# A change to a kernel

A Trainium2 kernel in Tile. Each change is traced through the code before it is run; then its result is given, and at the end why.

## The inputs

From the reference program:

~~~python
D_MODEL = 1024
BATCH = 1
SEQ = 1024
DEPTH = 1
N_M = 4
HD_M = 128
MW = N_M * HD_M
MLSTM_CHUNK = 128
CONV_W = 5
N_A = 4
HD_A = 64
AW = N_A * 2 * HD_A
D_MIX = MW + AW
Q_BLOCK = 128
REL_BUCKETS = 32
REL_MAX_DIST = 128
D_FF = 4 * D_MODEL
EPS = 1e-6
C_QK_M = 0
C_V_M = 2 * MW
C_O_M = 3 * MW
C_G = 4 * MW
C_Q_A = C_G + 4 * N_M
C_K_A = C_Q_A + AW
C_V_A = C_K_A + AW
D_IN = C_V_A + AW
kernel_name = 'hybrid_mlstm_diffattn_block'
_drawn_inputs = setup_inputs
def setup_inputs(seed: int = 0) -> dict:
    key = jax.random.key(seed)
    ks = jax.random.split(key, 20)
    f32 = jnp.float32
    nrm = lambda k, s, sc: jax.random.normal(k, s, f32) * sc
    forget_base = jnp.array([0.0, 1.0, 0.0, 1.0], f32)[:, None] * jnp.linspace(3.0, 6.0, N_M, dtype=f32)[None, :]
    return {
        'x': nrm(ks[0], (BATCH, SEQ, D_MODEL), 1.0),
        'norm1_g': 1.0 + nrm(ks[1], (DEPTH, D_MODEL), 0.02),
        'w_in': nrm(ks[2], (DEPTH, D_MODEL, D_IN), D_MODEL ** -0.5),
        'conv_w': nrm(ks[3], (DEPTH, CONV_W, 2 * MW), CONV_W ** -0.5),
        'conv_b': nrm(ks[4], (DEPTH, 2 * MW), 0.01),
        'gate_b': forget_base[None] + nrm(ks[5], (DEPTH, 4, N_M), 0.1),
        'mlstm_norm_g': 1.0 + nrm(ks[6], (DEPTH, MW), 0.02),
        'q_norm_g': 1.0 + nrm(ks[7], (DEPTH, HD_A), 0.02),
        'k_norm_g': 1.0 + nrm(ks[8], (DEPTH, HD_A), 0.02),
        'lambdas': nrm(ks[9], (DEPTH, 4, HD_A), 0.1),
        'diff_norm_g': 1.0 + nrm(ks[10], (DEPTH, AW), 0.02),
        'rel_bias': nrm(ks[11], (REL_BUCKETS, N_A), 0.5),
        'w_out': nrm(ks[12], (DEPTH, D_MIX, D_MODEL), D_MIX ** -0.5),
        'norm2_g': 1.0 + nrm(ks[13], (DEPTH, D_MODEL), 0.02),
        'w_ff1': nrm(ks[14], (DEPTH, D_MODEL, D_FF), D_MODEL ** -0.5),
        'w_ff2': nrm(ks[15], (DEPTH, D_FF, D_MODEL), D_FF ** -0.5),
    }
def setup_inputs(seed=0):
    import zlib
    import numpy as np
    out = dict(_drawn_inputs(seed))
    spreads = {}
    factors = {'conv_b': 8.0,
     'mlstm_norm_g': 7.942,
     'q_norm_g': 5.437,
     'k_norm_g': 5.831,
     'lambdas': 5.165,
     'diff_norm_g': 5.466,
     'norm2_g': 3.322}
    for name, (base, spread) in spreads.items():
        noise = np.random.default_rng([zlib.crc32(name.encode()), seed]).standard_normal(out[name].shape)
        drawn = base * np.exp(spread * noise) if base else spread * noise
        out[name] = __import__('jax').numpy.asarray(drawn.astype(out[name].dtype))
    for name, factor in factors.items():
        out[name] = (out[name] * factor).astype(out[name].dtype)
    return out
~~~

## The kernel

This version passes the check below. Parts that the changes do not touch are left out, as marked.

~~~python
import heapq
import math
from contextlib import ExitStack, nullcontext
import concourse.bass as bass
import concourse.tile as tile
from concourse import mybir
from concourse._compat import with_exitstack
from concourse.masks import make_identity
F32 = mybir.dt.float32
F32R = mybir.dt.float32r
AF = mybir.ActivationFunctionType
ALU = mybir.AluOpType
PSUM = bass.MemoryType.PSUM
P = 128
S = 1024
D = 1024
KT = D // P
NC = S // P
NH = 4
HB = 512
# ... lines 21 to 26 left out
NTOE = 1408
V_G1 = 0
V_CW = 8
V_CB = 48
V_MG = 56
V_DG = 60
V_G2 = 64
V_QG = 72
V_KG = 73
V_GI = 74
V_GF = 75
# ... lines 38 to 43 stand in the diff
    const = ctx.enter_context(tc.tile_pool(reuse_waits="tile", name="const", bufs=1))
    m_dram = tc.dram_tile([64, P], F32, name="m_dram")
    sc_dram = tc.dram_tile([64, P], F32, name="sc_dram")
    dec_dram = tc.dram_tile([64, 1], F32, name="dec_dram")
    bt_dram = tc.dram_tile([NH, 2048], F32, name="bt_dram")
    r_dram = tc.dram_tile([NC, P], F32, name="r_dram")
    vm_dram = tc.dram_tile([NC, P, 512], F32, name="vm_dram")
    va_dram = tc.dram_tile([NC, P, 512], F32, name="va_dram")
    k_dram = [[tc.dram_tile([P, 2, HB], F32, name=f"k_dram{h}{g}") for g in range(2)] for h in range(NH)]
    q_dram = [[tc.dram_tile([P, 2, HB], F32, name=f"q_dram{h}{g}") for g in range(2)] for h in range(NH)]
    mf_dram = [[tc.dram_tile([P, HB], F32, name=f"mf_dram{h}{g}") for g in range(2)] for h in range(NH)]
    y_dram = [[tc.dram_tile([P, HB], F32, name=f"y_dram{l}{n}") for n in range(KT)] for l in range(2)]
    x_dram = [tc.dram_tile([P, HB], F32, name=f"x_dram{c}") for c in range(N_FIRST)]
    g_dram = [[tc.dram_tile([2, P, HB], F32, name=f"g_dram{i}_{j}") for j in range(N_PAIR // 2)] for i in range(7)]
# ... lines 58 to 62 left out
    vecs = const.tile([P, V_LM], F32, name="vecs")
    def vcol(i, n=1):
        return vecs[:, i : i + n]
# ... lines 66 to 73 left out
    def parameters():
        nc.vector.tensor_scalar(mg, vcol(V_MG, 4), 0.5 * math.sqrt(P), None, op0=ALU.mult)
        nc.vector.tensor_scalar(dg, vcol(V_DG, 4), math.sqrt(P) * (1.0 - LAM_INIT), None, op0=ALU.mult)
        nc.vector.tensor_scalar(g2, vcol(V_G2, 8), math.sqrt(D), None, op0=ALU.mult)
        nc.vector.tensor_scalar(nqk, vcol(V_QG), vcol(V_KG), -8.0, op0=ALU.mult, op1=ALU.mult)
        for i in range(2):
            l = lam[:, 128 * i : 128 * i + 64]
            nc.vector.tensor_tensor_reduce(
                l, l, lam[:, 128 * i + 64 : 128 * i + 128], 1.0, 0.0, ALU.mult, ALU.add, lms[:, i : i + 1]
# ... lines 83 to 91 left out
    apool = actx.enter_context(tc.tile_pool(reuse_waits="tile", name="apool", bufs=1))
    hhi = [apool.tile([P, S], F32R, name=f"hhi{k}") for k in range(KT)]
    hlo = [apool.tile([P, S], F32R, name=f"hlo{k}") for k in range(KT)]
    rb = apool.tile([P, S], F32, name="rb")
    rcol = apool.tile([P, NC], F32, name="rcol")
    latest = [None]
    copied, earlier = [None], []
    def act(*args, **kw):
        copied[0] = nc.scalar.activation(*args, **kw).ins
    def issued():
        i = earlier[-4] if len(earlier) >= 4 else None
        return tc.issue_after(i) if i is not None else nullcontext()
    loaded = [None]
    def mm3(out, ahi, alo, bhi, blo, start, stop):
        nc.tensor.matmul(out, ahi, bhi, start=start, stop=False)
        nc.tensor.matmul(out, ahi, blo, start=False, stop=False)
        latest[0] = nc.tensor.matmul(out, alo, bhi, start=False, stop=stop).ins
    w2ctx, wctx = ExitStack(), ExitStack()
    wraw = w2ctx.enter_context(tc.tile_pool(reuse_waits="tile", name="wraw", bufs=1))
    for i in range(2):
        wraw.tile([P, 1056], F32, tag="raw", name=f"raw_first{i}", bufs=2)
    wraw.tile([P, 56], F32, name="between")
    wpools, wsize = [], (2176, 2176, 2176, 2048, 2176)
    for name, slots, ctx2 in (("wpool2", (0, 1), w2ctx), ("wpool3", (2, 3, 4), wctx)):
        wpools.append(ctx2.enter_context(tc.tile_pool(reuse_waits="tile", name=name, bufs=1)))
        for i in slots:
            wpools[-1].tile([P, wsize[i]], F32R, tag=f"w{i}", name=f"w_first{i}")
    wturn = [0]
    def w_both(i, name, n=1024):
        w = wpools[0 if i < 2 else 1].tile([P, wsize[i]], F32R, tag=f"w{i}", name=f"w_{name}")
        return w[:, 0:n], w[:, n : 2 * n]
    def w_tiles(name, n=1024):
        i = wturn[0] % (5 if len(wpools) == 2 else 2)
        wturn[0] += 1
        raw = wraw.tile([P, 1056], F32, tag="raw", name=f"raw_{name}", bufs=2)
        return *w_both(i, name, n), raw
    def wstage(name, lo_eng, n=1024):
        hi, lo, raw = w_tiles(name, n)
        def load(src, at, n):
            sl = slice(at, at + n)
            nc.sync.dma_start(raw[:, sl], src[:, sl])
            with issued():
                nc.scalar.activation(hi[:, sl], raw[:, sl], AF.Copy)
            lo_eng.tensor_tensor(lo[:, sl], raw[:, sl], hi[:, sl].bitcast(F32), op=ALU.subtract)
        return hi, lo, load
    def wsplit(src, name, lo_eng=None, n=1024):
        hi, lo, load = wstage(name, lo_eng or nc.gpsimd, n)
        load(src, 0, n)
        return hi[:, 0:n], lo[:, 0:n]
    gctx = ExitStack()
    gp = gctx.enter_context(tc.tile_pool(reuse_waits="tile", name="gates", bufs=1, side="right"))
    kgctx = ExitStack()
    kgp = kgctx.enter_context(tc.tile_pool(reuse_waits="tile", name="kgp", bufs=1, side="right"))
    sctx = ExitStack()
    stp = sctx.enter_context(tc.tile_pool(reuse_waits="tile", name="start", bufs=1, side="right"))
    order = ExitStack()
    order.enter_context(tc.manual_schedule())
    zs = [kgp.tile([P, 4, HB], F32, tag="z0", name="z0"), None]
    with tc.tile_pool(reuse_waits="tile", name="ps0", bufs=1, space=PSUM) as ps0:
        lam = stp.tile([P, 256], F32, name="lam")
        total = stp.tile([P, NC], F32, name="total")
        rpad = stp.tile([P, 32], F32, name="rpad")
# ... lines 154 to 178 stand in the diff
        hs = [hs[:, j] for j in range(4)]
        kt = [wraw.tile([P, 1056], F32, tag="raw", name=f"raw_k{i}", bufs=2) for i in range(2)]
        kr = [kt[j // 2][:, (j % 2) * HB : (j % 2 + 1) * HB] for j in range(4)]
        k1 = wpools[1].tile([P, wsize[4]], F32, tag="w4", name="raw_k1")
# ... lines 183 to 210 stand in the diff
        A12 = [parts_of(4 + j, H1) for j in range(4)]
# ... lines 212 to 381 stand in the diff
        def row_turn():
            nc.vector.tensor_copy(rpad[:, 0:NC], rcol)
            nc.vector.transpose(rrow, rpad)
# ... lines 385 to 411 stand in the diff
    psctxA = ExitStack()
    psA = psctxA.enter_context(tc.tile_pool(reuse_waits="tile", name="psA", bufs=2, space=PSUM))
    pending = []
    rate = [1, 1]
    def step():
        rate[1] += rate[0]
        n = int(rate[1])
        rate[1] -= n
        with tc.issue_after(latest[0]):
            while n > 0 and pending:
# ... lines 422 to 426 left out
    def drain():
        while pending:
# ... lines 429 to 440 left out
    def when(t, f, *args):
        heapq.heappush(table, (t + moved.get(len(made), 0.0), len(made), f, args))
        made.append(t)
    def tick():
        clock[0] += 1
        while table and table[0][0] < clock[0]:
            _, _, f, args = heapq.heappop(table)
            f(*args)
    def proj(src, name):
        earlier.append(copied[0])
        whi, wlo = wsplit(src, name)
        p = psA.tile([P, S], F32, tag="pj", name=f"pj_{name}")
        for half in range(2):
            sl = slice(half * HB, (half + 1) * HB)
            for k in range(KT):
                kk = slice(k * P, (k + 1) * P)
                mm3(p[:, sl], whi[:, kk], wlo[:, kk], hhi[k][:, sl], hlo[k][:, sl], k == 0, k == KT - 1)
# ... lines 458 to 460 left out
    def head_norm(pool, src, z, t, name):
        zt = z
        nc.scalar.activation(zt.rearrange("p (a b) -> p a b", a=src.shape[1]), src, AF.Copy, scale=rcol[:, t : t + 1])
# ... lines 464 to 466 left out
        nc.vector.tensor_reduce(ss, sq, axis=mybir.AxisListType.X, op=ALU.add)
        last = nc.vector.tensor_scalar(ss, ss, 64 * EPS, None, op0=ALU.add)
        rsqrt(ss, ss, 8)
        with tc.issue_after(last.ins):
            norm_end()
        z8 = zt.rearrange("p (a b) -> p a b", b=64)
        ends.append(lambda: nc.vector.tensor_tensor(z8, z8, ss[:, :, None].to_broadcast([P, 8, 64]), op=ALU.mult))
# ... lines 474 to 477 left out
    def head_turn(pool, tag, bufs, z, g, is_q):
        dst = q_dram if is_q else k_dram
# ... lines 480 to 484 left out
        for h in range(NH):
# ... lines 486 to 488 left out
            tags = tag.split()
            zz = pool.tile([P, 2, HB], F32, tag=tags[h % len(tags)], name=f"zz{is_q}{g}{h}", bufs=bufs).bitcast(F32R)
            if is_q:
                pr = p.rearrange("p (b t) -> p b t", t=P)[:, :, ::-1]
                zv = zz.rearrange("p i (b t) -> p i b t", t=P)
                act(zv[:, 0], pr, AF.Copy, scale=nqk)
                nc.vector.scalar_tensor_tensor(
                    zv[:, 1], pr, nqk, zv[:, 0].bitcast(F32), op0=ALU.mult, op1=ALU.subtract
                )
            else:
                act(zz[:, 0], p, AF.Copy)
                nc.vector.tensor_tensor(zz[:, 1], p, zz[:, 0].bitcast(F32), op=ALU.subtract)
            nc.scalar.dma_start(dst[h][g], zz.bitcast(F32))
# ... lines 502 to 504 left out
    def distance_bias():
# ... lines 506 to 509 left out
        for b, first, end in _buckets():
            nc.vector.tensor_scalar(
                bt[:, first:end], rt[:, b : b + 1].to_broadcast([NH, end - first]), -1.0, None, op0=ALU.mult
            )
        nc.scalar.dma_start(bt_dram, bt)
    def key_norm(t):
        zt = zs[t // 4][:, t % 4]
        sq = kgp.tile([P, 8, 64], F32, tag="zsq", name=f"zsqk{t}", bufs=2)
        nc.scalar.activation(sq.rearrange("p a b -> p (a b)"), zt, AF.Square, scale=rcol[:, t : t + 1])
# ... lines 519 to 525 left out
        def end():
# ... lines 527 to 539 left out
        nc.scalar.activation(w, w, AF.Exp, scale=-1.0)
# ... lines 541 to 566 left out
        for (rows, _), at in zip(dirs, (P - 1, 0)):
# ... lines 568 to 607 left out
        for (rows, _), at in zip(dirs, (P - 1, 0)):
# ... lines 609 to 620 left out
        for i, (src, dst) in enumerate(((u, ucol), (ws, wcol), (fl, fcol))):
# ... lines 622 to 625 left out
    kgp2 = zz2ctx.enter_context(tc.tile_pool(reuse_waits="tile", name="kgp2", bufs=1, side="right"))
# ... lines 627 to 629 left out
    zs.append(kgp2.tile([P, 4, HB], F32, name="z2"))
    z1 = gp.tile([P, 4, HB], F32, tag="z1", name="z1")
# ... lines 632 to 634 left out
    for t in range(NC):
        if t < NC - 1:
# ... lines 637 to 642 left out
            for n, (k, a, j) in enumerate((k, a, j) for k, a in blocks for j in range(2)):
                tt = slice(a * P, (a + 1) * P)
                hi, lo, _ = wqg[k // 2]
# ... lines 646 to 673 left out
    mpool = mpctx.enter_context(tc.tile_pool(reuse_waits="tile", name="mpool", bufs=1, side="right"))
# ... lines 675 to 692 left out
    W, PJ = {}, {4: pj0}
# ... lines 694 to 699 left out
    W[0], W[1] = ahead[1], ahead[2]
    def w_room(x):
        W[x] = w_tiles(f"c{x}" if x < 8 else f"va{x - 8}")
        nc.sync.dma_start(W[x][2][:, 0:1024], w_c[x] if x < 8 else w_va[x - 8])
    def w_hi(x):
        hi, _, raw = W[x]
        act(hi[:, 0:1024], raw[:, 0:1024], AF.Copy)
    def w_lo(x):
        hi, lo, raw = W[x]
        nc.gpsimd.tensor_tensor(lo[:, 0:1024], raw[:, 0:1024], hi[:, 0:1024].bitcast(F32), op=ALU.subtract)
    late = 0
    for t, x in need:
# ... lines 712 to 715 left out
        first = t + max(x - 8, 0) - 0.6
# ... lines 717 to 719 left out
    def g_room(h):
        raw = wraw.tile([P, 1056], F32, tag="raw", name=f"raw_o{h}", bufs=2)
        hi, lo = w_both(h, f"o{h}")
        gate_w[h][0] = hi, lo, raw
        nc.sync.dma_start(raw[:, 0:1024], w_c[8 + h])
    def g_hi(h):
        hi, _, raw = gate_w[h][0]
        act(hi[:, 0:1024], raw[:, 0:1024], AF.Copy)
    def g_lo(h):
        hi, lo, raw = gate_w[h][0]
# ... lines 730 to 756 left out
        def values():
            V["va"] = va = mpool.tile([P, NC, 129], F32, tag="va", name=f"va{h}", bufs=2)
            nc.gpsimd.memset(va[:, :, 128:129], 1.0)
            nc.sync.dma_start(va[:, :, 0:128], vm_dram[:, :, h * P : (h + 1) * P].rearrange("c p v -> p c v"))
        def load(g):
            V["e", g] = mpool.tile([P, 2, HB], F32, tag="e", name=f"e{h}{g}", bufs=2)
            V["qs", g] = mpool.tile([P, 2, HB], F32, tag="qs", name=f"qs{h}{g}", bufs=2)
            for src, dst in ((m_dram, V["e", g]), (sc_dram, V["qs", g])):
                nc.sync.dma_start(
                    dst,
                    bass.AP(
                        tensor=src.tensor, offset=src.offset + (h * 8 + 4 * g) * P,
                        ap=[[0, P], [32 * P, 2], [1, HB]],
                    ),
                )
# ... lines 772 to 789 left out
            V["kt", g] = kt = mpool.tile([P, 2, HB], F32, tag="ktw", name=f"kt{h}{g}", bufs=2)
# ... lines 791 to 831 left out
        def scaled(g):
            qs = V["qs", g]
            nc.vector.tensor_tensor(
                qs, q[0][:, None, g * HB : (g + 1) * HB].to_broadcast([P, 2, HB]), qs, op=ALU.mult
            )
# ... lines 837 to 839 left out
                V["to", g] = mpool.tile([P, 4, 2, 129], F32, tag="to", name=f"to{h}{g}", bufs=2)
# ... lines 841 to 914 left out
        nc.scalar.activation(vt, p, AF.Copy, scale=rcol[:, t : t + 1])
# ... lines 916 to 919 left out
        turn = [(j, k, range(3)) for k in range(KT) for j in range(2)]
# ... lines 921 to 947 left out
        for half in range(2):
# ... lines 949 to 977 left out
    for tag, bufs in (("pl", 2), ("pav", 1), ("pw", 1)):
# ... lines 979 to 981 left out
    items = []
    for half in range(2):
# ... lines 984 to 990 left out
        h, half, hd = it.h, it.half, it.head
# ... lines 992 to 997 left out
        first = h * 2048 + 128 * (4 - 4 * half)
        nc.sync.dma_start(hd.toe, bass.AP(tensor=bt_dram.tensor, offset=bt_dram.offset + first, ap=[[1, P], [1, NTOE]]))
    def att_load_v(it):
        h, half, hd = it.h, it.half, it.head
# ... lines 1002 to 1039 left out
        it.ats[j2] = at = tpool.tile([P, HB], F32, tag="at", name=f"at{it.qb}{it.h}{j2}", bufs=4)
# ... lines 1041 to 1058 left out
        h, half = items[0].h, items[0].half
# ... lines 1060 to 1091 left out
    A = dict(
        G0=-0.05, G1=0.219, E0=0.984, E1=1.396, W=1.626, A0=2.667, A1=2.819, C0=2.714, C1=2.824, P=3.534, SQ=3.666,
        RS=3.676, ON=3.783, TU=4.131, TH=4.141, TL=4.177, LD=-2.901, LV=-1.095, PF=-4, PS=1.015, PE=0.388, PT=1.671,
        PB=1.957, PW=-3.566, PH=-2.613, PL=-1.973, PX=-0.258, SW=15.195, OF=18.423, OS=0.979, OE=0.323, OQ=0.587,
        OA=1.385, OW=-3.888, OH=-2.551, OL=-2.267, HF=34.3, HS=0.375, LM=33, HE=0.3, HQ=0.415, HA=0.425, HW=-1.4,
        HH=-0.861, HL=-0.4, HX=-3.083, S2=35.3, N0=36.2, N1=36.9, XN=37.278, XD=0.78, XH=1.108, XL=1.118, WN=37.523,
# ... lines 1098 to 1100 left out
    def split_ahead(tiles, src, lo_eng, t, pre, floor=-99.0):
        T = {}
        def room():
            T[0] = tiles()
            nc.sync.dma_start(T[0][2][:, 0:1024], src)
        def hi():
            act(T[0][0][:, 0:1024], T[0][2][:, 0:1024], AF.Copy)
        def lo():
            h, l, raw = T[0]
            lo_eng.tensor_tensor(l[:, 0:1024], raw[:, 0:1024], h[:, 0:1024].bitcast(F32), op=ALU.subtract)
# ... lines 1111 to 1115 left out
    def gate_pieces():
        w_at = [A["PF"] + 4 * h * A["PS"] for h in range(NH)]
        for h in range(NH):
            T = gate_w[h] if h < 2 else split_ahead(lambda h=h: w_tiles(f"o{h}"), w_c[8 + h], nc.gpsimd, w_at[h], "P")
# ... lines 1120 to 1122 left out
        sl = slice(g * HB, (g + 1) * HB)
# ... lines 1124 to 1131 left out
        def room():
            V["mf"] = spool.tile([P, HB], F32, tag="mf", name=f"mfo{h}{g}")
            nc.sync.dma_start(V["mf"], mf_dram[h][g])
# ... lines 1135 to 1165 left out
    def w_out(n, half=0):
        raw = opool.tile([P, 1024], F32, tag="raw", name=f"raw_wo{half}{n}", bufs=2)
        hi = opool.tile([P, 1024], F32R, tag="woh", name=f"hi_wo{half}{n}", bufs=3)
        return hi, opool.tile([P, 1024], F32R, tag="wol", name=f"lo_wo{half}{n}", bufs=3), raw
    def first_half():
        sl = slice(0, HB)
# ... lines 1172 to 1184 left out
        def add():
            if n == 0:
                acc[0] = opool.tile([P, HB], F32, tag="yacc", name="yacc0")
            nc.vector.tensor_tensor(y[0][n], V["p"], y[0][n], op=ALU.add)
# ... lines 1189 to 1230 left out
        hi, lo, _ = V["w"][0]
# ... lines 1232 to 1264 left out
        for p, first, end in parts_at[n]:
# ... lines 1266 to 1271 left out
    def run(until):
        while table and table[0][0] < until:
            _, _, f, args = heapq.heappop(table)
            f(*args)
# ... lines 1276 to 1283 left out
    yq.append([y1pool.tile([P, 2, HB], F32, tag=f"y1_{j}", name=f"y1_{j}") for j in range(KT // 2)])
    y.append([yq[1][n // 2][:, n % 2] for n in range(KT)])
    def parts(pool, name, shape, tag=None, bufs=1):
        return [pool.tile(shape, F32R, tag=f"{tag or name}{x}", name=f"{name}{x}", bufs=bufs) for x in "hl"]
    def cut_hi(dst, src, idx=slice(None)):
        nc.scalar.activation(dst[0][idx], src, AF.Copy)
    def cut_lo(dst, src, idx=slice(None)):
        nc.vector.tensor_tensor(dst[1][idx], src, dst[0][idx].bitcast(F32), op=ALU.subtract)
# ... lines 1292 to 1347 left out
    bank = {}
    def product(p, wf, wi, i, start, stop):
        for k in range(4):
            kt = slice(k * P, (k + 1) * P)
            wh, wl = (x[wi][:, kt] for x in wf)
            xh, xl = (x[:, k] for x in xf[i])
            go = start and k == 0
            nc.tensor.matmul(p, wh, xh, start=go, stop=False, skip_group_check=True)
            nc.tensor.matmul(p, wh, xl, start=False, stop=False, skip_group_check=True)
            nc.tensor.matmul(p, wl, xh, start=False, stop=stop and k == 3, skip_group_check=True)
# ... lines 1358 to 1361 left out
        bank[c, x] = psF.tile([P, HB], F32, tag=f"q{q}", name=f"m{c}_{x}")
        return bank[c, x]
    at = lambda i: (slice(None), i)
# ... lines 1365 to 1389 left out
    t1, tv, tw, sq1, sq2, gs1, gs2 = {}, {}, {}, {}, {}, {}, {}
    sub, add = ALU.subtract, ALU.add
    def mlp_tile(tag, c, bufs=1):
        return mpool2.tile([P, HB], F32, tag=tag, name=f"{tag}_{c}", bufs=bufs)
    def store(i, c, src, eng=nc.sync):
        eng.dma_start(g_dram[i - 1][c // 2][c % 2], src)
    def relu2(t, src=None, to=None):
# ... lines 1397 to 1401 left out
        t1[c] = mlp_tile("x1", c, 2)
# ... lines 1403 to 1412 left out
        t1[c] = mlp_tile("x1", f"b{c}", 2)
# ... lines 1414 to 1561 left out
    za, zs, zd, zt = [None] * NJ, [None] * NJ, [None] * NJ, {}
# ... lines 1563 to 1571 left out
    def z_tile(name, tag, bufs=1, pool="z"):
# ... lines 1573 to 1580 left out
        zs[j] = z_load(z_tile(f"zs{j}", f"zs{j}"), j, 1, 0)
# ... lines 1582 to 1635 left out
        for q, eng in enumerate((nc.scalar, nc.sync)):
# ... lines 1637 to 1640 left out
    def room(d, n, name, tag):
        if n % 2 == 0:
            t = y1pool.tile([P, 2, HB], F32, tag=f"y1_{tag + n // 2}", name=f"{name}{n}")
            d[n], d[n + 1] = t[:, 0], t[:, 1]
# ... lines 1645 to 1699 left out
    for _, _, f, args in sorted(table, key=lambda x: x[:2]):
# ... lines 1701 to 1704 left out
    first = [1, 2, 3, 4, 5, 6, 7, 8, 12, 16, 23, 32, 46, 64, 91]
# ... lines 1706 to 1730 left out
    vec = np.zeros((P, V_N), np.float32)
# ... lines 1732 to 1744 left out
    ins = {
        "xT": np.ascontiguousarray(np.asarray(x)[0].T).reshape(KT, P, S),
        "xR": np.ascontiguousarray(np.asarray(x)[0]).reshape(NC, P, D),
        "w_v": block(w[:, 1024:1536]),
        "w_k": block(w[:, 2576:3088]),
        "w_c": ctile(cols),
# ... lines 1751 to 1759 left out
    arrays, args = {}, []
# ... lines 1761 to 1769 left out
~~~

## The check

Each version is built for the chip and then run in the instruction-level simulator with its race detector on. The run must end, and the outputs must be finite and agree with the reference within bounds. A version can fail by a data race, a semaphore race, a deadlock, NaN or inf, wrong values, a read of memory that it has not written, or a refusal by the build. The simulator fills memory that was never written with NaN and refuses most reads of bytes that still belong to an earlier tile. Tile gives a tile its slot at its first write; tiles of one tag take their slots in the order in which the code first writes them, while other ready work may be reordered; a deadlock over slots is found when the kernel is built.

## Change 1, to the kernel above

~~~diff
--- before.py
+++ after.py
@@ -38,6 +38,73 @@
 V_LM = 76
 V_N = V_LM + 256
 N_HALF = 528
+class Plan:
+    def __init__(self):
+        self.jobs = []
+    def job(self, how, reads, writes, due=None):
+        self.jobs.append([how, reads, writes, due])
+    def run(self):
+        jobs, n = self.jobs, len(self.jobs)
+        before = [set() for _ in jobs]
+        after = [set() for _ in jobs]
+        writer, readers, pe = {}, {}, None
+        for i, (how, reads, writes, _) in enumerate(jobs):
+            for r in reads:
+                if r in writer:
+                    before[i].add(writer[r])
+            for w in writes:
+                before[i].update(readers.get(w, ()))
+                if w in writer:
+                    before[i].add(writer[w])
+            for r in reads:
+                readers.setdefault(r, set()).add(i)
+            for w in writes:
+                writer[w], readers[w] = i, set()
+            if "PE" in how:
+                before[i].update(() if pe is None else (pe,))
+                pe = i
+            before[i].discard(i)
+            for k in before[i]:
+                after[k].add(i)
+        def cost(how):
+            return min(3.0 + c[0] / 380 if e in ("SP", "POOL") else c[0] + (0.3 if e == "PE" else 0.12) for e, c in how.items())
+        latest, at = [None] * n, {}
+        k = 0
+        for i, (how, *_) in enumerate(jobs):
+            if "PE" in how:
+                at[i] = 4.9 + 0.682 * k
+                k += 1
+        for i in reversed(range(n)):
+            how, _, _, due = jobs[i]
+            t = min([latest[k] for k in after[i]] + [200.0 if due is None else due]) - cost(how)
+            latest[i] = min(t, at.get(i, t))
+        free = dict.fromkeys(("PE", "ACT", "DVE", "SP", "POOL", "NO"), 0.8)
+        dma, end, left, out = 0.8, {}, set(range(n)), []
+        while left:
+            best = []
+            for i in left:
+                if any(k not in end for k in before[i]):
+                    continue
+                ready = max([end[k] for k in before[i]] + [0.0])
+                for e, (c, f) in jobs[i][0].items():
+                    start = max(ready, free[e])
+                    best.append((start, latest[i], i, e, c, f))
+            first = min(x[0] for x in best)
+            near = [x for x in best if x[0] <= first + 0.2]
+            i = min(near, key=lambda x: (x[1], x[2]))[2]
+            start, _, i, e, c, f = min((x for x in best if x[2] == i), key=lambda x: x[0] + (x[4] + (1.2 if x[3] == "DVE" else 0.0) if x[3] in ("ACT", "DVE") else 0))
+            if e in ("SP", "POOL"):
+                free[e] = start + (0.45 if e == "SP" else 0.7)
+                dma = max(dma, free[e] + 1.4) + c / (380 if e == "SP" else 200)
+                end[i] = dma + 0.6
+            else:
+                free[e] = start + c
+                end[i] = start + c + (0.3 if e == "PE" else 0.12 if e != "NO" else 0.0)
+            left.remove(i)
+            out.append((start, len(out), f))
+        self.end = max(end.values())
+        for _, _, f in sorted(out, key=lambda x: x[:2]):
+            f()
 @with_exitstack
 def hybrid_block_kernel(ctx: ExitStack, tc: tile.TileContext, xT, xR, w_v, w_k, w_c, w_va, w_qg, w_o, w_1, w_2, vec, rel, outT):
     nc = tc.nc
@@ -154,25 +221,20 @@
         rrow = stp.tile([P, 32], F32, name="rrow")
         H1, H2 = slice(0, HB), slice(HB, S)
         sub, add, mult = ALU.subtract, ALU.add, ALU.mult
-        jobs = []
-        def at(t, f, *args, **kw):
-            jobs.append((t, len(jobs), f, args, kw))
-        G = 0.682
-        T0 = 4.7
-        def pe(p, i):
-            return T0 + G * (16 * p + i)
-        def load(dst, s, eng=nc.sync):
-            eng.dma_start(dst, s)
+        plan = Plan()
+        job = plan.job
         def half(tag, name):
             return stp.tile([P, HB], F32, tag=tag, name=name)
         def two(tag, name, dt=F32):
             return [stp.tile([P, 2, HB], dt, tag=f"{tag}{i}", name=f"{name}{i}") for i in range(2)]
         def each(x):
             return [x[j // 2][:, j % 2] for j in range(4)]
+        def flat(x):
+            return x.rearrange("p a b -> p (a b)")
         x12, x21 = ([half(f"{g}{j}", f"xt{g}{j}") for j in range(4)] for g in ("xc", "xb"))
         x11, x22 = each(two("xa", "xta")), each(two("xd", "xtd"))
         v1 = two("v", "xtv")
-        v1j = each(v1)
+        n1 = each(v1)
         sb = [stp.tile([P, 2, HB], F32R, tag=f"s{j}", name=f"sums{j}") for j in range(4)]
         stp.tile([P, 32], F32, name="above")
         hs = gp.tile([P, 4, HB], F32, tag="z1", name="hs")
@@ -183,28 +245,50 @@
         k1 = [k1[:, j * HB : (j + 1) * HB] for j in range(4)]
         X = [ps0.tile([P, HB], F32, tag=f"x{t}", name=f"pv{t}") for t in range(4)]
         Z = [None] * 4
+        g1 = [vcol(V_G1 + k) for k in range(KT)]
         def src(w, j):
             return w[j // 2][:, (j % 2) * HB : (j % 2 + 1) * HB]
-        load(kr[0], src(w_k, 0), nc.scalar)
+        nc.scalar.dma_start(kr[0], src(w_k, 0))
         for _ in range(9):
             nc.tensor.matmul(X[0][:, 0:P], ones, ones, start=True, stop=True)
         nc.scalar.activation(mhalf, ones[:, 0:16], AF.Copy, scale=-0.5)
-        load(vecs[:, 0:V_CW], vec[:, 0:V_CW])
-        for j in range(4):
-            load(x11[j], xT[j][:, H1])
-            if j > 0:
-                load(kr[j], src(w_k, j))
-        for j in range(4):
-            load(x12[j], xT[4 + j][:, H1])
-            load(k1[j], src(w_k[2:], j))
-        for j in range(4):
-            load(x21[j], xT[j][:, H2])
-            load(x22[j], xT[4 + j][:, H2])
-        for i in range(2):
-            load(v1[i].rearrange("p a b -> p (a b)"), w_v[2 + i])
-        load(vecs[:, V_CW:], vec[:, V_CW:V_LM])
-        load(lam, vec[:, V_LM:])
-        g1 = [vcol(V_G1 + k) for k in range(KT)]
+        def load(reads, writes, f, kb=256, due=None):
+            job({"SP": (kb, f)}, reads, writes, due)
+        def add_in(reads, writes, dst, x, kb=512):
+            job({"POOL": (kb, lambda: nc.gpsimd.dma_start(dst(), x(), accum_op=add))}, reads + writes, writes)
+        def dma(dst, x):
+            return lambda: nc.sync.dma_start(dst, x)
+        def on_dve(d, f, reads, writes, due=None):
+            job({"DVE": (d, f)}, reads, writes, due)
+        def on_act(d, f, reads, writes, due=None):
+            job({"ACT": (d, f)}, reads, writes, due)
+        def hi(dst, x, reads, writes, g=None, both=True, d=1.0):
+            def a():
+                nc.scalar.activation(dst()[0], x(), AF.Copy, scale=1.0 if g is None else g)
+            def v():
+                if g is None:
+                    nc.vector.tensor_copy(dst()[0], x())
+                else:
+                    nc.vector.tensor_scalar(dst()[0], x(), g, None, op0=mult)
+            how = {"ACT": ((0.63 if g is None else 0.72) * d, a)}
+            if both:
+                how["DVE"] = ((0.44 if g is None else 0.5) * d, v)
+            job(how, reads + ([] if g is None else ["vecs"]), writes)
+        def lo(dst, x, reads, writes, g=None, d=1.0):
+            def f():
+                h, l = dst()[:2]
+                if g is None:
+                    nc.vector.tensor_tensor(l, x(), h.bitcast(F32), op=sub)
+                else:
+                    nc.vector.scalar_tensor_tensor(l, x(), g, h.bitcast(F32), op0=mult, op1=sub)
+            on_dve((0.7 if g is None else 0.76) * d, f, reads + ([] if g is None else ["vecs"]), writes)
+        def split(dst, x, at, name, g=None, both=True):
+            hi(dst, x, [at], [name + "h"], g, both)
+            lo(dst, x, [at, name + "h"], [name + "l"], g)
+        def mul_add(out, x, g, y, reads, writes, op=add):
+            on_dve(0.76, lambda: nc.vector.scalar_tensor_tensor(out, x, g, y, op0=mult, op1=op), reads + ["vecs"], writes)
+        def scaled(out, x, g, reads, writes):
+            on_dve(0.5, lambda: nc.vector.tensor_scalar(out, x, g, None, op0=mult), reads, writes)
         def parts_of(k, cols):
             return hhi[k][:, cols], hlo[k][:, cols]
         A11 = [parts_of(j, H1) for j in range(4)]
@@ -212,170 +296,179 @@
         A21 = [parts_of(j, H2) for j in range(4)]
         A22 = [parts_of(4 + j, H2) for j in range(4)]
         SB = [(x[:, 0], x[:, 1]) for x in sb]
-        def pair(slot, name):
-            h, l = w_both(slot, name)
-            return [(h[:, i * HB : (i + 1) * HB], l[:, i * HB : (i + 1) * HB]) for i in range(2)]
         W = {}
-        def room(name, i, slot):
-            W.setdefault(name, [None] * 4)[2 * i : 2 * i + 2] = pair(slot, f"{name}_{i}")
-        def hi(dst, x, g=None):
-            if g is None:
-                nc.scalar.activation(dst[0], x, AF.Copy)
-            else:
-                nc.scalar.activation(dst[0], x, AF.Copy, scale=g)
-        def lo(dst, x):
-            nc.vector.tensor_tensor(dst[1], x, dst[0].bitcast(F32), op=sub)
-        def lo_g(dst, x, g):
-            nc.vector.scalar_tensor_tensor(dst[1], x, g, dst[0].bitcast(F32), op0=mult, op1=sub)
-        def whi(name, j, x):
-            hi(W[name][j], x)
-        def whi_v(name, j, x):
-            nc.vector.tensor_copy(W[name][j][0], x)
-        def wlo(name, j, x):
-            lo(W[name][j], x)
-        def mul_add(out, x, g, y, op=add):
-            nc.vector.scalar_tensor_tensor(out, x, g, y, op0=mult, op1=op)
-        def scaled(out, x, g):
-            nc.vector.tensor_scalar(out, x, g, None, op0=mult)
-        def add_in(dst, s):
-            nc.gpsimd.dma_start(dst, s, accum_op=add)
-        for i in range(2):
-            at(0, room, "k0", i, i)
-            at(0, room, "k1", i, 2 + i)
-        for j in range(4):
-            t = 4.0 + 1.4 * j
-            at(t, hi, A11[j], x11[j], g1[j])
-            at(t - 0.1, whi_v if j == 0 else whi, "k0", j, kr[j])
-            at(t + 0.6, lo_g, A11[j], x11[j], g1[j])
-            at(t + 0.7, wlo, "k0", j, kr[j])
-            at(t + 0.8, scaled, kr[j], kr[j], -1.0)
-            at(t + 1.5, add_in, kr[j], src(w_v, j))
-            t = 10.0 + 1.4 * j
-            at(t, hi, A12[j], x12[j], g1[4 + j])
-            at(t + 0.1, whi, "k1", j, k1[j])
-            at(t + 0.6, lo_g, A12[j], x12[j], g1[4 + j])
-            at(t + 0.7, wlo, "k1", j, k1[j])
-        at(16.05, room, "t1", 0, 0)
-        at(16.05, room, "t1", 1, 1)
-        n1 = v1j
-        for j in range(4):
-            t = 18.0 + 2.2 * j
-            at(t - 1.0, scaled, hs[j], x22[j], g1[4 + j])
-            at(t - 0.3, mul_add, hs[j], x21[j], g1[j], hs[j])
-            at(t + 0.5, hi, SB[j], hs[j])
-            at(t + 0.6, whi, "t1", j, kr[j])
-            at(t + 1.1, lo, SB[j], hs[j])
-            at(t + 1.2, wlo, "t1", j, kr[j])
-            at(t + 0.9, scaled, n1[j], v1j[j], -1.0)
-            at(29.0 + 1.0 * j, hi, A22[j], x22[j], g1[4 + j])
-            at(35.5 + 0.8 * j, lo_g, A22[j], x22[j], g1[4 + j])
-        for i in range(2):
-            at(26.4 + 2 * i, add_in, kt[i][:, 0:S], v1[i].rearrange("p a b -> p (a b)"))
-            at(31.0 + i, add_in, v1[i].rearrange("p a b -> p (a b)"), w_v[i])
-        for j in range(4):
-            at(28.0 + 1.4 * j, mul_add, hs[j], x11[j], g1[j], hs[j], sub)
-            at(28.8 + 1.4 * j, hi, A21[j], hs[j])
-            at(29.5 + 1.4 * j, lo, A21[j], hs[j])
-        at(26.95, room, "t2", 0, 2)
-        at(26.95, room, "t2", 1, 3)
-        for j in range(4):
-            at(31.5 + 1.4 * j, whi, "t2", j, kr[j])
-            at(32.3 + 1.4 * j, wlo, "t2", j, kr[j])
-        for i in range(2):
-            at(38.4 + i, add_in, kt[i][:, 0:S], w_k[2 + i])
-        for i in range(2):
-            at(37.7, room, "t3", i, (4, 0)[i])
-        d = x21
-        for j in range(4):
-            at(38.8 + 0.8 * j, lambda j=j: nc.vector.tensor_tensor(d[j], x21[j], x11[j], op=sub))
-            at(39.5 + 1.3 * j, hi, SB[j], d[j], g1[j])
-            at(42.0 + 1.4 * j, lo_g, SB[j], d[j], g1[j])
-            at(39.9 + 1.4 * j, whi, "t3", j, n1[j])
-            at(42.6 + 1.4 * j, wlo, "t3", j, n1[j])
-            at(49.0 + 0.8 * j, mul_add, x12[j], x12[j], g1[4 + j], hs[j])
-        v1b, x21b = [None] * 2, [None] * 4
-        def load_v1(i):
-            v1b[i] = stp.tile([P, 2, HB], F32, tag=f"xd{i}", name=f"xtw{i}")
-            load(v1b[i].rearrange("p a b -> p (a b)"), w_v[2 + i])
-        def v1p(j):
-            return v1b[j // 2][:, j % 2]
-        def load_x21(j):
-            x21b[j] = half(f"xb{j}", f"xtx{j}")
-            load(x21b[j], xT[j][:, H2])
-        for i in range(2):
-            at(39.0 + i, load_v1, i)
-            at((37.8, 48.7)[i], room, "v1", i, 1 + i)
-            at((54.2, 54.2)[i], room, "t4", i, (4, 3)[i])
-        for j in range(4):
-            at((43.5, 50.0)[j // 2] + 0.8 * (j % 2), lambda j=j: whi("v1", j, v1p(j)))
-            at((48.2, 52.0)[j // 2] + 0.8 * (j % 2), lambda j=j: wlo("v1", j, v1p(j)))
-            at(52.0 + 1.0 * j, hi, A21[j], x12[j])
-            at(53.0 + 1.0 * j, lo, A21[j], x12[j])
-            at(58.0 + 1.2 * j, whi, "t4", j, kr[j])
-            at(59.5 + 1.2 * j, wlo, "t4", j, kr[j])
-            at(50.5 + 0.1 * j, load_x21, j)
-            at(pe(6, 0) + 0.7 * j, lambda j=j: hi(A21[j], x21b[j], g1[j]))
-            at(pe(6, 0) + 0.7 * j + 0.6, lambda j=j: lo_g(A21[j], x21b[j], g1[j]))
+        def room(name, slots):
+            for i, slot in enumerate(slots):
+                def f(i=i, slot=slot):
+                    h, l = w_both(slot, f"{name}_{i}")
+                    for y in range(2):
+                        sl = slice(y * HB, (y + 1) * HB)
+                        W[name, 2 * i + y] = h[:, sl], l[:, sl]
+                job({"NO": (0.0, f)}, [], [f"w{slot}{y}{x}" for y in range(2) for x in "hl"])
+        def wat(slots, j):
+            return f"w{slots[j // 2]}{j % 2}"
+        def wsplit2(name, slots, j, x, at):
+            split(lambda: W[name, j], x, at, wat(slots, j))
         def bank(t):
             Z[t] = ps0.tile([P, HB], F32, tag=f"z{t}", name=f"pvz{t}")
-        def product(out, a, b, j, t, start, stop):
-            tt = slice(t * P, (t + 1) * P)
-            (ah, al), (bh, bl) = a[j], b[j]
-            o = out[t]
-            for n, (x, y) in enumerate(((ah, bh), (ah, bl), (al, bh))):
-                latest[0] = nc.tensor.matmul(
-                    o, x[:, tt], y, start=start and j == 0 and n == 0, stop=stop and j == 3 and n == 2,
-                    skip_group_check=True,
-                ).ins
         turn = [(i // 4, i % 4) for i in range(8)] + [(2 + m % 2, m // 2) for m in range(8)]
-        plan = (
-            (X, A11, "k0", True, False), (Z, A12, "k1", True, True), (Z, SB, "t1", True, False),
-            (X, A21, "t2", False, False), (X, SB, "t3", False, False), (Z, A21, "v1", False, True),
-            (X, A22, "t4", False, True),
-        )
-        for p, (out, a, b, start, stop) in enumerate(plan):
-            for i, (j, t) in enumerate(turn):
-                if out is Z and start and j == 0:
-                    at(pe(p, i) - 0.001, bank, t)
-                at(pe(p, i), lambda *z: product(z[0], z[1], W[z[2]], *z[3:]), out, a, b, j, t, start, stop)
+        def product(to, a, an, name, slots, start, stop):
+            for j, t in turn:
+                if to == "Z" and start and j == 0:
+                    job({"NO": (0.0, lambda t=t: bank(t))}, [], [f"Z{t}"])
+                def f(j=j, t=t):
+                    tt = slice(t * P, (t + 1) * P)
+                    (ah, al), (bh, bl) = a[j], W[name, j]
+                    o = (X if to == "X" else Z)[t]
+                    for n, (x, y) in enumerate(((ah, bh), (ah, bl), (al, bh))):
+                        latest[0] = nc.tensor.matmul(
+                            o, x[:, tt], y, start=start and j == 0 and n == 0, stop=stop and j == 3 and n == 2,
+                            skip_group_check=True,
+                        ).ins
+                w = wat(slots, j)
+                ab = [f"{to}{t}"]
+                job({"PE": (0.682, f)}, [f"{an}{j}h", f"{an}{j}l", w + "h", w + "l"] + ([] if start and j == 0 else ab), ab)
+        load([], ["vecs"], dma(vecs[:, 0:V_CW], vec[:, 0:V_CW]), 4)
+        for j in range(4):
+            load([], [f"p{j}"], dma(x11[j], xT[j][:, H1]))
+            if j > 0:
+                load([], [f"kr{j}"], dma(kr[j], src(w_k, j)))
+        for j in range(4):
+            load([], [f"q{j}"], dma(x12[j], xT[4 + j][:, H1]))
+            load([], [f"k1{j}"], dma(k1[j], src(w_k[2:], j)))
+        for j in range(4):
+            load([], [f"r{j}"], dma(x21[j], xT[j][:, H2]))
+            load([], [f"t{j}"], dma(x22[j], xT[4 + j][:, H2]))
+        for i in range(2):
+            load([], [f"n{2 * i}", f"n{2 * i + 1}"], dma(flat(v1[i]), w_v[2 + i]), 512)
+        load([], ["vecs2"], dma(vecs[:, V_CW:], vec[:, V_CW:V_LM]), 34)
+        load([], ["lam"], dma(lam, vec[:, V_LM:]), 128)
+        K0, K1, T1, T2, T3, V1, T4 = (0, 1), (2, 3), (0, 1), (2, 3), (4, 0), (1, 2), (4, 3)
+        room("k0", K0)
+        room("k1", K1)
+        for j in range(4):
+            split(lambda j=j: A11[j], lambda j=j: x11[j], f"p{j}", f"A{j}", g1[j], False)
+            wsplit2("k0", K0, j, lambda j=j: kr[j], f"kr{j}")
+        product("X", A11, "A", "k0", K0, True, False)
+        for j in range(4):
+            split(lambda j=j: A12[j], lambda j=j: x12[j], f"q{j}", f"B{j}", g1[4 + j], False)
+            wsplit2("k1", K1, j, lambda j=j: k1[j], f"k1{j}")
+            job({"NO": (0.0, lambda: None)}, [f"k1{j}"], [f"w4{j // 2}h", f"w4{j // 2}l"])
+        for t in range(4):
+            on_act(0.62, lambda t=t: nc.scalar.activation(zs[0][:, t], X[t], AF.Copy), [f"X{t}"], [f"z0{t}"])
+        product("Z", A12, "B", "k1", K1, True, True)
+        for t in range(4):
+            on_dve(0.69, lambda t=t: nc.vector.tensor_tensor(zs[0][:, t], Z[t], zs[0][:, t], op=add),
+                   [f"Z{t}", f"z0{t}"], [f"z0{t}"])
+        for j in range(4):
+            scaled(kr[j], kr[j], -1.0, [f"kr{j}"], [f"kr{j}"])
+            add_in([], [f"kr{j}"], lambda j=j: kr[j], lambda j=j: src(w_v, j), 256)
+            scaled(hs[j], x22[j], g1[4 + j], [f"t{j}", "vecs"], [f"h{j}"])
+            mul_add(hs[j], x21[j], g1[j], hs[j], [f"r{j}", f"h{j}"], [f"h{j}"])
+        room("t1", T1)
+        for j in range(4):
+            split(lambda j=j: SB[j], lambda j=j: hs[j], f"h{j}", f"S{j}")
+            wsplit2("t1", T1, j, lambda j=j: kr[j], f"kr{j}")
+        product("Z", SB, "S", "t1", T1, True, False)
+        for j in range(4):
+            mul_add(hs[j], x11[j], g1[j], hs[j], [f"p{j}", f"h{j}"], [f"h{j}"], sub)
+            scaled(n1[j], n1[j], -1.0, [f"n{j}"], [f"n{j}"])
+        for i in range(2):
+            n, k = [f"n{2 * i}", f"n{2 * i + 1}"], [f"kr{2 * i}", f"kr{2 * i + 1}"]
+            add_in(n, k, lambda i=i: kt[i][:, 0:S], lambda i=i: flat(v1[i]))
+            add_in([], n, lambda i=i: flat(v1[i]), lambda i=i: w_v[i])
+        room("t2", T2)
+        for j in range(4):
+            split(lambda j=j: A21[j], lambda j=j: hs[j], f"h{j}", f"C{j}")
+            wsplit2("t2", T2, j, lambda j=j: kr[j], f"kr{j}")
+        for i in range(2):
+            add_in([], [f"kr{2 * i}", f"kr{2 * i + 1}"], lambda i=i: kt[i][:, 0:S], lambda i=i: w_k[2 + i])
+        product("X", A21, "C", "t2", T2, False, False)
         u2 = []
         def keep(t):
             if t == 0:
                 u2.append(kgp.tile([P, 4, HB], F32, tag="z1", name="u2"))
             nc.scalar.activation(u2[0][:, t], X[t], AF.Copy)
-        vr = {}
+        for t in range(4):
+            on_act(0.62, lambda t=t: keep(t), [f"X{t}", "u2"] if t else [f"X{t}"], ["u2"] if t == 0 else [f"u2{t}"])
+        for j in range(4):
+            on_dve(0.7, lambda j=j: nc.vector.tensor_tensor(x21[j], x21[j], x11[j], op=sub), [f"r{j}", f"p{j}"], [f"r{j}"])
+            split(lambda j=j: A22[j], lambda j=j: x22[j], f"t{j}", f"D{j}", g1[4 + j])
+        room("t3", T3)
+        for j in range(4):
+            split(lambda j=j: SB[j], lambda j=j: x21[j], f"r{j}", f"S{j}", g1[j])
+            wsplit2("t3", T3, j, lambda j=j: n1[j], f"n{j}")
+        product("X", SB, "S", "t3", T3, False, False)
+        vr, v1b, x21b, xr, wqg = {}, {}, {}, {}, {}
         def keep3(t):
-            vr[4 + t] = half(f"xc{t}", f"vr{4 + t}")
+            if t % 2 == 0:
+                x = stp.tile([P, 2, HB], F32, tag=f"v{t // 2}", name=f"vr{4 + t}")
+                vr[4 + t], vr[5 + t] = x[:, 0], x[:, 1]
             nc.scalar.activation(vr[4 + t], X[t], AF.Copy)
+        for t in range(4):
+            on_act(0.62, lambda t=t: keep3(t), [f"X{t}"], [f"n{t}", f"n{t + 1}"] if t % 2 == 0 else [f"n{t}"])
+            on_dve(0.69, lambda t=t: nc.vector.tensor_tensor(vr[4 + t], Z[t], vr[4 + t], op=add), [f"Z{t}", f"n{t}"], [f"n{t}"])
+        for j in range(4):
+            mul_add(x12[j], x12[j], g1[4 + j], hs[j], [f"q{j}", f"h{j}"], [f"q{j}"])
+        def load_v1(i):
+            x = v1b[i] = stp.tile([P, 2, HB], F32, tag=f"xd{i}", name=f"xtw{i}")
+            nc.sync.dma_start(flat(x), w_v[2 + i])
+        def v1p(j):
+            return v1b[j // 2][:, j % 2]
+        for i in range(2):
+            load([], [f"t{2 * i}", f"t{2 * i + 1}"], lambda i=i: load_v1(i), 512)
+        room("v1", V1)
+        for j in range(4):
+            split(lambda j=j: A21[j], lambda j=j: x12[j], f"q{j}", f"C{j}")
+            wsplit2("v1", V1, j, lambda j=j: v1p(j), f"t{j}")
+        product("Z", A21, "C", "v1", V1, False, True)
         def values(t):
             if t % 2 == 0:
                 x = stp.tile([P, 2, HB], F32, tag=f"xd{t // 2}", name=f"vr{t}")
                 vr[t], vr[t + 1] = x[:, 0], x[:, 1]
             nc.vector.tensor_tensor(vr[t], Z[t], u2[0][:, t], op=add)
-        def values_out(t):
-            nc.scalar.activation(vr[t], vr[t], AF.Copy, scale=rcol[:, t : t + 1])
-            nc.scalar.dma_start(vm_dram[t], vr[t])
+        for t in range(4):
+            on_dve(0.69, lambda t=t: values(t), [f"Z{t}", "u2", f"u2{t}"], [f"t{t}", f"t{t + 1}"] if t % 2 == 0 else [f"t{t}"])
+        room("t4", T4)
+        for j in range(4):
+            wsplit2("t4", T4, j, lambda j=j: kr[j], f"kr{j}")
+        product("X", A22, "D", "t4", T4, False, True)
+        def load_x21(j):
+            x21b[j] = half(f"xb{j}", f"xtx{j}")
+            nc.sync.dma_start(x21b[j], xT[j][:, H2])
         def keys_out(t):
             if t == 0:
                 zs[1] = kgp.tile([P, 4, HB], F32, tag="z1", name="z1")
             nc.scalar.activation(zs[1][:, t], X[t], AF.Copy)
+        end = 4.9 + 0.682 * 112
+        for j in range(4):
+            load([], [f"r{j}"], lambda j=j: load_x21(j))
+            split(lambda j=j: A21[j], lambda j=j: x21b[j], f"r{j}", f"C{j}", g1[j])
         for t in range(4):
-            e = lambda p, t=t: pe(p, 9.9 + 2 * t) + 0.3
-            at(e(0), lambda t=t: nc.scalar.activation(zs[0][:, t], X[t], AF.Copy))
-            at(e(1), lambda t=t: nc.vector.tensor_tensor(zs[0][:, t], Z[t], zs[0][:, t], op=add))
-            at(e(3), keep, t)
-            at(e(4), keep3, t)
-            at(e(4) + 0.7, lambda t=t: nc.vector.tensor_tensor(vr[4 + t], Z[t], vr[4 + t], op=add))
-            at(e(5), values, t)
-            at(67.0 + 0.8 * t, values_out, 4 + t)
-            at(e(5) + 3.0, values_out, t)
-            at(e(6), keys_out, t)
-        xr = {}
+            w = ["u2"] + [f"u2{i}" for i in range(1, 4)]
+            on_act(0.62, lambda t=t: keys_out(t), [f"X{t}", "z1"] if t else [f"X{t}"], ["z1"] + w if t == 0 else [f"z1{t}"], end)
+        def query_room(i, slot):
+            h, l = (x.rearrange("p (i n) -> p i n", i=2)[:, :, 544 - N_HALF :] for x in w_both(slot, f"qa{i}", 1088))
+            raw = wraw.tile([P, 1056], F32, tag="raw", name=f"raw_qa{i}", bufs=2)
+            raw = raw.rearrange("p (i n) -> p i n", i=2)
+            nc.sync.dma_start(raw, w_qg[i].rearrange("p (i n) -> p i n", i=2))
+            wqg[i] = h, l, raw
+        for i, slot in enumerate((0, 1, 2, 4)):
+            y = i % 2
+            k = [f"kr{2 * y}", f"kr{2 * y + 1}"]
+            load([], [f"w{slot}{y}{x}" for y in range(2) for x in "hl"] + k, lambda i=i, slot=slot: query_room(i, slot), 528)
+            hi(lambda i=i: wqg[i], lambda i=i: wqg[i][2], k, [f"Q{i}h"], d=1.73)
+            on_dve(1.26, lambda i=i: nc.vector.tensor_tensor(wqg[i][1], wqg[i][2], wqg[i][0].bitcast(F32), op=sub),
+                   k + [f"Q{i}h"], [f"Q{i}l"], end + 1.36 * i)
         def row_load(t):
             xr[t] = stp.tile([P, 2, HB], F32, tag=f"xa{t % 2}", name=f"xr{t}")
-            load(xr[t].rearrange("p a b -> p (a b)"), xR[t])
+            nc.sync.dma_start(flat(xr[t]), xR[t])
         def row_square(t):
             nc.scalar.activation(xr[t], xr[t], AF.Square, accum_out=total[:, t : t + 1])
+        for t in range(NC):
+            y = 2 * (t % 2)
+            load([], [f"p{y}", f"p{y + 1}"], lambda t=t: row_load(t), 512)
+            on_act(1.25, lambda t=t: row_square(t), [f"p{y}", f"p{y + 1}"], [f"p{y}", f"p{y + 1}", f"total{t}"], 58.0 + 2 * t)
         def row_factor():
             nc.vector.tensor_scalar(rcol, total, 1.0 / D, EPS, op0=mult, op1=add)
             rsqrt(rcol, rcol, NC)
@@ -385,27 +478,18 @@
             for g in range(4):
                 nc.gpsimd.dma_start(r_dram[:, 32 * g : 32 * g + 32], rrow[32 * g : 32 * g + NC, :])
             nc.gpsimd.dma_start(rb, bass.AP(tensor=r_dram.tensor, offset=r_dram.offset, ap=[[0, P], [1, S]]))
-        at(15.0, nc.gpsimd.memset, rpad, 0.0)
-        at(47.5, parameters)
-        for t in range(NC):
-            at(41.3 + 2.6 * t, row_load, t)
-            at(44.0 + 2.6 * t, row_square, t)
-        at(63.0, row_factor)
-        at(65.5, row_turn)
-        wqg = {}
-        def query_room(i, slot):
-            h, l = (x.rearrange("p (i n) -> p i n", i=2)[:, :, 544 - N_HALF :] for x in w_both(slot, f"qa{i}", 1088))
-            raw = wraw.tile([P, 1056], F32, tag="raw", name=f"raw_qa{i}", bufs=2)
-            raw = raw.rearrange("p (i n) -> p i n", i=2)
-            load(raw, w_qg[i].rearrange("p (i n) -> p i n", i=2))
-            wqg[i] = h, l, raw
-        for i, (slot, t1, t2) in enumerate(((0, 67.3, 70.2), (1, 67.4, 71.6), (2, 72.9, 74.6), (4, 76.0, 77.4))):
-            at(t1, query_room, i, slot)
-            at(t2, lambda i=i: hi(wqg[i], wqg[i][2]))
-            at(t2 + 1.2, lambda i=i: lo(wqg[i], wqg[i][2]))
-        for _, _, f, args, kw in sorted(jobs, key=lambda x: x[:2]):
-            f(*args, **kw)
+        nc.gpsimd.memset(rpad, 0.0)
+        on_dve(2.0, parameters, ["vecs2", "lam"], ["param"], 70.0)
+        on_dve(2.0, row_factor, [f"total{t}" for t in range(NC)], ["rcol"], 76.0)
+        on_dve(0.5, row_turn, ["rcol"], ["rb"], 80.0)
+        plan.run()
         order.close()
+    for n, t in enumerate((4, 5, 6, 7, 0, 1, 2, 3)):
+        if n % 2 == 0:
+            nc.scalar.activation(vr[t], vr[t], AF.Copy, scale=rcol[:, t : t + 1])
+        else:
+            nc.vector.tensor_scalar(vr[t], vr[t], rcol[:, t : t + 1], None, op0=ALU.mult)
+        nc.sync.dma_start(vm_dram[t], vr[t])
     sctx.close()
     mctx = ExitStack()
     psM = mctx.enter_context(tc.tile_pool(reuse_waits="tile", name="psM", bufs=2, space=PSUM))
~~~

### Trace

1. The hunks in order.
 - Hunk 1 adds `class Plan`, a build-time list scheduler. It derives edges from string names and calls each `f()` in planned order.
 - Hunk 2 replaces timed `at(...)` calls by `plan.job`, keeping tiles xa, xb, xc, xd, v, s0..s3 and hs.
 - Hunk 3 turns the loads into SP jobs and adds `hi`, `lo`, `split` and `add_in`; `hi` may now go to DVE.
 - Hunk 4 covers rooms on w0..w4, seven products over banks X0..X3 and Z0..Z3, and the evacuations. `keep3` moves from tag xc to tag v. Query rooms and row loads become jobs.
 - Hunk 5 issues `memset` of rpad before the plan and makes `parameters`, `row_factor` and `row_turn` jobs. It moves the scaling of vr and the `vm_dram` stores after `order.close()`.

2. Does `Plan.run` keep every name edge in the emitted order? A job enters `best` only if every `before` is in `end`, and its start is `max(ready, free[e])`. `end` is never below the predecessor's start, and `sorted(out, key=x[:2])` breaks ties by selection order. For "NO", end equals start, so a dependent may tie, but it was appended later. Within one engine `free` never decreases, so order holds there too. The emission is topological. RAW, WAR and WAW edges are all made (`writer`, `readers`), and PE jobs are chained by `pe`. The planned times are only estimates; emission sets program order, and Tile adds the real waits from the accesses.

3. Do the rooms follow the last reader of each w slot?
 - Slot 0 runs k0, t1, t3, qa0. `room("t1", K)` writes w00h..w01l, so it waits for the 16 K0 products that read them. Half 1 of t3 waits for T1's products in the same way.
 - Slot 1 runs k0, t1, v1, qa1; slot 2 runs k1, t2, v1, qa2; slot 3 runs k1, t2, t4; slot 4 runs k1 raw, t3, t4, qa3.
 - `wat((4,0), j)` gives w40, w41, w00, w01 for j=0..3, which matches `W[name, 2*i+y]`.

4. Slot 4's first hand-over looks weak. The job `{"NO": ...}, [f"k1{j}"], [w4...]` reads k1j, so it waits for the load only, not for the k1 splits. Room t3_0 can therefore run before k1 is read. Is that a fault? The room only calls `w_both`, and a slot changes at first write. The first write is the t3 split of n0. That needs `add_in([], n, ...)`, which needs `add_in(n, k, ...)`, which needs the T1 splits of kr0 and kr1, which need room t1, hence all K0 products (4.9 + 16·0.682 ≈ 15.8). Two accumulate DMAs then follow, at over 2 us each, so n0 is ready past 20. The k1 splits are due before K1's products at about 15.8, k1 is loaded around 10 to 14, and `near` picks the smallest `latest`. They are emitted well earlier. The missing name edge does not bite by this arithmetic, although no edge guarantees it.

5. Weights by hand. kr is scaled by -1 after the k0 split readers, then w_v is added: v0-k0 for t1. `kt += v1` with n=-v1 gives v0-k0-v1 for t2. n += w_v gives v0-v1 for t3. kr += w_k[2+i] gives v0-k0-v1+k1 for t4. Each in-place write names kr or n and so waits for the splits listed above it; the `lo` also lists `at`, so neither half reads late. Inputs: hs = h21+h22, then h11-hs, then x12·g+hs; all are the removed formulas.

6. The PSUM groups. X starts in K0, is copied to zs[0], and continues in T2, T3 and T4 with start False. Each product lists X{t} as read and written, so it follows the reading copy. Z gets a fresh tile through `bank` before T1; that job writes Z{t} and so follows the zs[0] add. The add in keep3's loop reads Z after T1 and before V1 writes it, because V1's products are listed later. Eight banks, 4 + 4, are unchanged.

7. Tiles changing owner.
 - keep3 t=0 makes a v0 tile and writes n0,n1, after the t3 splits of both; t=1 writes n1, behind t=0; t=2 does the same with n2,n3.
 - `load_v1(0)` takes xd0 after the t0,t1 readers (hs scale, D splits). `values(0)` takes it after the v1 splits; values(1) waits on t1, whose writer is values(0).
 - `keys_out(0)` takes kgp z1 and writes u2,u21,u22,u23, so all four `values` readers precede it.
 - row_load t names p0,p1 or p2,p3, which match xa0 and xa1; row t+2 waits for the square of row t.
 - `load_x21` writes r{j} after the t3 S splits; the final C splits wait for V1's reads.

8. Query rooms: qa0 names kr0,kr1, the raw tile kt[0]; qa2 names the same and waits for Q0's hi and lo. If qa1 were emitted first, kt[1] is already free for it under kr2,kr3. The hi and lo results need no w name before later consumers, since slots are next taken outside the plan.

9. Closures. Lambdas bind i, j or t by default; `name, j` in wsplit2 are parameters. `hi, lo, _ = wqg[...]`, `at = lambda`, and `for half` rebind names at kernel level, but only after `plan.run()`. `vr`, `v1b`, `x21b`, `xr` and `wqg` exist before any job runs.

10. New operands. `tensor_scalar(F32R out, x, g)` and `tensor_copy` to F32R run on DVE in SBUF; the lo is `x*g - hi` of whichever engine wrote hi, so the residual fits. The vecs columns are loaded under "vecs", and parameters waits on "vecs2" and "lam". rpad is fully zeroed by the memset ahead of row_turn.

11. vr out: after `order.close()`, the loop reads vr[4..7,0..3] and rcol, all written in the plan. Stores go by sync, and `sctx.close()` comes after. rcol is an apool tile. No later plan job retakes v or xd. Tile orders the DMA after its scale. The Trainium skill's SBUF page says DVE takes operand partitions from dim 0, and vr slices keep that.

12. Space: no new tag or larger shape appears; the vr halves reuse v0,v1 at [P,2,HB].

13. The riskiest access is the t3 write to slot 4 with only `[f"k1{j}"]` on its marker. It is closed by the chain through `add_in([], n, ...)` and by the `latest` choice. Nothing certain fails; a pass is forecast, with residual risk in slot hand-over at build.

Verdict before the run: it passes the check (chance of passing: 80 in 100).

### Result

The version passed the check.

## Why change 1 passed

A near version read memory that it had not written, or went out of bounds:

~~~text
RuntimeError: Attempt to read data for sbuf tensor vecs_184 (id: 8) accessed memory that's uninitialized
~~~

From that version to this one:

~~~diff
--- before.py
+++ after.py
@@ -93,5 +93,5 @@
             near = [x for x in best if x[0] <= first + 0.2]
             i = min(near, key=lambda x: (x[1], x[2]))[2]
-            start, _, i, e, c, f = min((x for x in best if x[2] == i), key=lambda x: x[0] + (x[4] if x[3] in ("ACT", "DVE") else 0))
+            start, _, i, e, c, f = min((x for x in best if x[2] == i), key=lambda x: x[0] + (x[4] + (1.2 if x[3] == "DVE" else 0.0) if x[3] in ("ACT", "DVE") else 0))
             if e in ("SP", "POOL"):
                 free[e] = start + (0.45 if e == "SP" else 0.7)
@@ -274,5 +274,5 @@
             if both:
                 how["DVE"] = ((0.44 if g is None else 0.5) * d, v)
-            job(how, reads, writes)
+            job(how, reads + ([] if g is None else ["vecs"]), writes)
         def lo(dst, x, reads, writes, g=None, d=1.0):
             def f():
@@ -282,10 +282,10 @@
                 else:
                     nc.vector.scalar_tensor_tensor(l, x(), g, h.bitcast(F32), op0=mult, op1=sub)
-            on_dve((0.7 if g is None else 0.76) * d, f, reads, writes)
+            on_dve((0.7 if g is None else 0.76) * d, f, reads + ([] if g is None else ["vecs"]), writes)
         def split(dst, x, at, name, g=None, both=True):
             hi(dst, x, [at], [name + "h"], g, both)
             lo(dst, x, [at, name + "h"], [name + "l"], g)
         def mul_add(out, x, g, y, reads, writes, op=add):
-            on_dve(0.76, lambda: nc.vector.scalar_tensor_tensor(out, x, g, y, op0=mult, op1=op), reads, writes)
+            on_dve(0.76, lambda: nc.vector.scalar_tensor_tensor(out, x, g, y, op0=mult, op1=op), reads + ["vecs"], writes)
         def scaled(out, x, g, reads, writes):
             on_dve(0.5, lambda: nc.vector.tensor_scalar(out, x, g, None, op0=mult), reads, writes)
~~~

`Plan.run` emits jobs in planned order, and Tile can only order a read after a write already issued. So `vecs[:, 0:V_CW]` must be issued before the first operand `g1[j]`. The old kernel issued that load directly, ahead of all timed jobs; now it is an SP job, and only name edges hold it in front.

The line that keeps it right is `job(how, reads + ([] if g is None else ["vecs"]), writes)`, with the same term in `lo` and `mul_add`. The loader writes `["vecs"]`, so each scaled split gets it in `before`, and the load's `latest` is pulled ahead of the first product's target start of 4.9.

The near version lacks those terms; its message reports an uninitialised read of `vecs_184`. The other line that differs adds 1.2 to the DVE score when a job's engine is chosen; it makes no edge, so it cannot by itself hold the load in front. There the named dependent was `scaled` on `hs`, much later, so the load had a late `latest`. All ready SP loads share one start, and `min(near, key=lambda x: (x[1], x[2]))` takes the smallest `latest`: the x and weight loads could go first, and `A11` splits be issued before `vecs` was loaded. The message names no reader; the ACT `scale=g` of the first `hi` is likely. The rule comes from the code plus the checker's written-memory test. An early read on a chip is not run.

The trace in hindsight. The forecast was right. Steps 2 and 10 carry the result: edges become emission order, and `vecs` is a name; step 10 never quotes the terms that attach `vecs` to the splits, and the trace ranked slot 4 as riskiest instead.
Step 3: "the 16 K0 products that read them" is false: w00 and w01 are read for j=0,1 only, 8 products. Its `room("t1", K)` is printed as `room("t1", T1)`.
Step 4: "hence all K0 products" is false for n0: slot 0 needs the first 8, and the target start after them is 4.9 + 8·0.682 ≈ 10.4 (these values only bound `latest`; they are not planned starts). "due before K1's products at about 15.8" fits j=0 only; j=2 is first used at product index 24, about 21.3. Its load times were a guess.
Step 6: "Each product lists X{t} as read and written" is not true of K0's j=0 products, which list it as written only; the later products on X do list both.
The pass settles the slot 4 doubt for this emitted order only; no edge guarantees it.

To carry over. When direct issues become jobs of a build-time list scheduler ordered by named edges, check that every job lists every tile it reads, scale columns included, so that the load is emitted before its first reader.
